# Split of two resident weight loads by partition, and a group of small copies before the output stores on the sync queue

A Trainium2 kernel in raw Bass, reviewed for correctness before it was run.

## The reference

~~~python
import math
import jax, jax.numpy as jnp
from jax import lax
import numpy as np
D_MODEL = 1024
BATCH = 1
SEQ = 256
DEPTH = 2
N_MIXERS = 3
N_ATTN_LAYERS = len(range(0, DEPTH, N_MIXERS))
N_CONV_LAYERS = len(range(1, DEPTH, N_MIXERS))
N_SGU_LAYERS = len(range(2, DEPTH, N_MIXERS))
ATTN_HEADS = 8
ATTN_HEAD_DIM = D_MODEL // (2 * ATTN_HEADS)
Q_BLOCK = 128
REL_BUCKETS = 32
REL_MAX_DIST = 128
CONV_WIDTH = 3
SGU_CHUNK = 128
SGU_GROUPS = 8
SGU_GROUP_DIM = D_MODEL // SGU_GROUPS
PEER_HEADS = 8
PEER_NKEYS = 128
PEER_EXPERTS = PEER_NKEYS * PEER_NKEYS
PEER_KEY_DIM = 256
PEER_HALF = PEER_KEY_DIM // 2
PEER_TOPK = 16
PEER_TOKEN_BLOCK = 128
EPS = 1e-6
kernel_name = "hybrid_diffattn_shortconv_gmlp_peer"
F32 = jnp.float32
def rmsnorm(x, g):
    xf = x.astype(F32)
    y = xf * lax.rsqrt(jnp.mean(xf * xf, axis=-1, keepdims=True) + EPS)
    return (y * g.astype(F32)).astype(x.dtype)
def rel_bucket(dist):
    n = jnp.maximum(dist, 0)
    max_exact = REL_BUCKETS // 2
    nf = jnp.maximum(n, 1).astype(F32)
    large = max_exact + (jnp.log(nf / max_exact) / math.log(REL_MAX_DIST / max_exact)
                         * (REL_BUCKETS - max_exact)).astype(jnp.int32)
    large = jnp.minimum(large, REL_BUCKETS - 1)
    return jnp.where(n < max_exact, n, large)
def lambda_init_fn(layer_idx):
    return 0.8 - 0.6 * math.exp(-0.3 * layer_idx)
def diff_attention(h, w_qkv, q_gain, k_gain, lam_q1, lam_k1, lam_q2, lam_k2, sub_gain, w_o,
                   rel_bias, lam_init):
    B, S, D = h.shape
    H, DH = ATTN_HEADS, ATTN_HEAD_DIM
    qkv = h @ w_qkv
    q = rmsnorm(qkv[..., :D].reshape(B, S, H, 2, DH), q_gain)
    k = rmsnorm(qkv[..., D:2 * D].reshape(B, S, H, 2, DH), k_gain)
    v = qkv[..., 2 * D:].reshape(B, S, H, 2 * DH)
    lam = (jnp.exp(jnp.sum(lam_q1.astype(F32) * lam_k1.astype(F32)))
           - jnp.exp(jnp.sum(lam_q2.astype(F32) * lam_k2.astype(F32))) + lam_init)
    scale = DH ** -0.5
    pos = jnp.arange(S, dtype=jnp.int32)
    outs = []
    for blk in range(S // Q_BLOCK):
        start = blk * Q_BLOCK
        end = start + Q_BLOCK
        dist = pos[start:end, None] - pos[None, :end]
        bias = jnp.transpose(rel_bias[rel_bucket(dist)], (2, 0, 1)).astype(F32)
        logits = (jnp.einsum('bqhmd,bkhmd->bhmqk', q[:, start:end], k[:, :end]).astype(F32) * scale
                  + bias[None, :, None])
        logits = jnp.where(dist >= 0, logits, -jnp.inf)
        p = jax.nn.softmax(logits, axis=-1)
        attn = (p[:, :, 0] - lam * p[:, :, 1]).astype(v.dtype)
        outs.append(jnp.einsum('bhqk,bkhe->bqhe', attn, v[:, :end]))
    o = jnp.concatenate(outs, axis=1)
    o = rmsnorm(o, sub_gain) * (1.0 - lam_init)
    return o.reshape(B, S, D) @ w_o
def short_conv(h, w_in, conv_w, w_out):
    D = h.shape[-1]
    bcx = h @ w_in
    b_gate, c_gate, xin = bcx[..., :D], bcx[..., D:2 * D], bcx[..., 2 * D:]
    z = c_gate * xin
    zc = lax.conv_general_dilated(z, conv_w[:, None, :].astype(z.dtype), window_strides=(1,),
                                  padding=[(CONV_WIDTH - 1, 0)],
                                  dimension_numbers=('NWC', 'WIO', 'NWC'),
                                  feature_group_count=D)
    return (b_gate * zc) @ w_out
def spatial_gating_mlp(h, w_in, v_gain, w_s, b_s, w_out):
    B, S, D = h.shape
    z = jax.nn.gelu(h @ w_in)
    u, v = z[..., :D], rmsnorm(z[..., D:], v_gain)
    v = v.reshape(B, S // SGU_CHUNK, SGU_CHUNK, SGU_GROUPS, SGU_GROUP_DIM)
    mask = jnp.tril(jnp.ones((SGU_CHUNK, SGU_CHUNK), dtype=bool))
    w = jnp.where(mask[None], w_s, 0.0).astype(v.dtype)
    sv = (jnp.einsum('gts,bnsgc->bntgc', w, v)
          + jnp.transpose(b_s, (1, 0))[None, None, :, :, None])
    return (u * sv.reshape(B, S, D)) @ w_out
def peer_ffn(h, w_q, sub_keys, u_tab, v_tab):
    B, S, D = h.shape
    T = B * S
    xt = h.reshape(T, D)
    q = (xt @ w_q).reshape(T, PEER_HEADS, 2, PEER_HALF)
    s = jnp.einsum('thpd,hpkd->thpk', q, sub_keys).astype(F32)
    s_top, i_top = lax.top_k(s, PEER_TOPK)
    cand = (s_top[:, :, 0, :, None] + s_top[:, :, 1, None, :]).reshape(T, PEER_HEADS, -1)
    cand_idx = (i_top[:, :, 0, :, None] * PEER_NKEYS + i_top[:, :, 1, None, :]).reshape(T, PEER_HEADS, -1)
    best, pos = lax.top_k(cand, PEER_TOPK)
    idx = jnp.take_along_axis(cand_idx, pos, axis=-1)
    gates = jax.nn.softmax(best, axis=-1)
    def expert_block(args):
        xb, ib, gb = args
        act = jnp.einsum('chkd,cd->chk', u_tab[ib], xb)
        act = (jax.nn.gelu(act.astype(F32)) * gb).astype(xb.dtype)
        return jnp.einsum('chk,chkd->cd', act, v_tab[ib])
    nb = T // PEER_TOKEN_BLOCK
    out = lax.map(expert_block, (xt.reshape(nb, PEER_TOKEN_BLOCK, D),
                                 idx.reshape(nb, PEER_TOKEN_BLOCK, PEER_HEADS, PEER_TOPK),
                                 gates.reshape(nb, PEER_TOKEN_BLOCK, PEER_HEADS, PEER_TOPK)))
    return out.reshape(B, S, D)
def setup_inputs(seed: int = 0) -> dict:
    key = jax.random.key(seed)
    ks = iter(jax.random.split(key, 32))
    D = D_MODEL
    NA, NC, NS = N_ATTN_LAYERS, N_CONV_LAYERS, N_SGU_LAYERS
    DH = ATTN_HEAD_DIM
    def nrm(shape, scale):
        return jax.random.normal(next(ks), shape, F32) * scale
    return {
        "x": nrm((BATCH, SEQ, D), 1.0),
        "rel_bias": nrm((REL_BUCKETS, ATTN_HEADS), 0.5),
        "norm_mix": 1.0 + nrm((DEPTH, D), 0.02),
        "norm_ffn": 1.0 + nrm((DEPTH, D), 0.02),
        "attn_w_qkv": nrm((NA, D, 3 * D), D ** -0.5),
        "attn_q_gain": 1.0 + nrm((NA, DH), 0.02),
        "attn_k_gain": 1.0 + nrm((NA, DH), 0.02),
        "attn_lam_q1": nrm((NA, DH), 0.1),
        "attn_lam_k1": nrm((NA, DH), 0.1),
        "attn_lam_q2": nrm((NA, DH), 0.1),
        "attn_lam_k2": nrm((NA, DH), 0.1),
        "attn_sub_gain": 1.0 + nrm((NA, 2 * DH), 0.02),
        "attn_w_o": nrm((NA, D, D), D ** -0.5),
        "conv_w_in": nrm((NC, D, 3 * D), D ** -0.5),
        "conv_w": nrm((NC, CONV_WIDTH, D), CONV_WIDTH ** -0.5),
        "conv_w_out": nrm((NC, D, D), D ** -0.5),
        "sgu_w_in": nrm((NS, D, 2 * D), D ** -0.5),
        "sgu_v_gain": 1.0 + nrm((NS, D), 0.02),
        "sgu_w_s": nrm((NS, SGU_GROUPS, SGU_CHUNK, SGU_CHUNK), SGU_CHUNK ** -0.5),
        "sgu_b_s": 1.0 + nrm((NS, SGU_GROUPS, SGU_CHUNK), 0.02),
        "sgu_w_out": nrm((NS, D, D), D ** -0.5),
        "peer_w_q": nrm((DEPTH, D, PEER_HEADS * PEER_KEY_DIM), D ** -0.5),
        "peer_keys": nrm((DEPTH, PEER_HEADS, 2, PEER_NKEYS, PEER_HALF), PEER_HALF ** -0.5),
        "peer_u": nrm((DEPTH, PEER_EXPERTS, D), D ** -0.5),
        "peer_v": nrm((DEPTH, PEER_EXPERTS, D), 0.25),
    }
def reference(x, rel_bias, norm_mix, norm_ffn,
              attn_w_qkv, attn_q_gain, attn_k_gain, attn_lam_q1, attn_lam_k1, attn_lam_q2,
              attn_lam_k2, attn_sub_gain, attn_w_o,
              conv_w_in, conv_w, conv_w_out,
              sgu_w_in, sgu_v_gain, sgu_w_s, sgu_b_s, sgu_w_out,
              peer_w_q, peer_keys, peer_u, peer_v):
    h = x
    for i in range(DEPTH):
        m, j = i % N_MIXERS, i // N_MIXERS
        hn = rmsnorm(h, norm_mix[i])
        if m == 0:
            y = diff_attention(hn, attn_w_qkv[j], attn_q_gain[j], attn_k_gain[j],
                               attn_lam_q1[j], attn_lam_k1[j], attn_lam_q2[j], attn_lam_k2[j],
                               attn_sub_gain[j], attn_w_o[j], rel_bias, lambda_init_fn(i))
        elif m == 1:
            y = short_conv(hn, conv_w_in[j], conv_w[j], conv_w_out[j])
        else:
            y = spatial_gating_mlp(hn, sgu_w_in[j], sgu_v_gain[j], sgu_w_s[j], sgu_b_s[j],
                                   sgu_w_out[j])
        h = h + y
        h = h + peer_ffn(rmsnorm(h, norm_ffn[i]), peer_w_q[i], peer_keys[i], peer_u[i], peer_v[i])
    return h
_drawn_inputs = setup_inputs
def setup_inputs(seed=0):
    import zlib
    import numpy as np
    out = dict(_drawn_inputs(seed))
    spreads = {}
    factors = {'attn_lam_q2': 2.799, 'attn_lam_k2': 5.201, 'attn_lam_k1': 2.87}
    for name, (base, spread) in spreads.items():
        noise = np.random.default_rng([zlib.crc32(name.encode()), seed]).standard_normal(out[name].shape)
        drawn = base * np.exp(spread * noise) if base else spread * noise
        out[name] = __import__('jax').numpy.asarray(drawn.astype(out[name].dtype))
    for name, factor in factors.items():
        out[name] = (out[name] * factor).astype(out[name].dtype)
    return out
~~~

## The kernel before

This version passed the check below.

Parts that the change does not touch are left out, as marked.

~~~python
import math
from contextlib import ExitStack
import numpy as np
import concourse.bass as bass
from concourse import mybir
F32 = mybir.dt.float32
U32 = mybir.dt.uint32
ALU = mybir.AluOpType
ACT = mybir.ActivationFunctionType
AX = mybir.AxisListType
P = 128
D = 1024
SEQ = 256
DEPTH = 2
KT = D // P
HEADS = 8
DH = 64
BUCKETS = 32
MAX_DIST = 128
PH = 8
TOPK = 16
NKEYS = 128
EXPERTS = NKEYS * NKEYS
SLOTS = PH * TOPK
RING = 8
WINDOWS = DEPTH * (SEQ // P)
ALL = WINDOWS * SLOTS
CHUNK = 512
EPS = 1e-6
LAM_INIT = 0.8 - 0.6 * math.exp(-0.3 * 0)
LOW = -3.0e38
MASKED = -1.0e30
def bucket_of_distance():
    dist = P + np.arange(P)[:, None] - np.arange(SEQ)[None, :]
    n = np.maximum(dist, 0)
    exact = BUCKETS // 2
    nf = np.maximum(n, 1).astype(np.float32)
    large = exact + (np.log(nf / exact) / math.log(MAX_DIST / exact) * (BUCKETS - exact)).astype(np.int32)
    row = np.where(n < exact, n, np.minimum(large, BUCKETS - 1))
    return np.where(dist < 0, BUCKETS, row)
CONSTS = {}
for _name, _size in (("ident", P), ("iota", TOPK), ("gain_mix", DEPTH * KT), ("gain_ffn", DEPTH * KT), ("qk_gain", 2),
                     ("sub_gain", 1), ("taps", 3 * KT), ("lam", 4 * DH)):
    CONSTS[_name] = (sum(size for _, size in CONSTS.values()), _size)
CONST_COLUMNS = sum(size for _, size in CONSTS.values())
def steady_of(n):
    start = (n - 1) * SLOTS
    return {name: start + at for name, at in AT[n].items()}
AT = (
    {},
    dict(q0=12, k0=22, q1=30, k1=56,
         logits0=24, bias0=25, max0=29, exp0=30, diff0=34, turn0=37, values0=40,
         logits1=58, bias1=59, max1=63, exp1=64, diff1=68, turn1=71, values1=74,
         norm0=45, norm1=76, gain=54, y0=49, y1=80, out00=68, out10=72, out01=82, out11=86, h0=86, f0=87, h1=90, f1=91, scale=91,
         wq0=94, wq1=104, wq2=120, wq3=134),
    dict(x=3, in2=8, in4=16, in3=24, in5=32, in0=40, in1=48, z0=26, z1=42, turn_z0=27, turn_z1=43, turn_g0=49, turn_g1=57,
         conv0=30, conv1=46, gain=20, times0=55, times1=59, out00=62, out10=66, out01=70, out11=74, h0=74, f0=75, h1=78, f1=79,
         scale=79, wq0=84, wq1=98, wq2=152, wq3=176),
    dict(x=3, in2=8, in4=16, in5=32, in3=40, in0=56, in1=64, z0=26, z1=50, turn_z0=27, turn_z1=51, turn_g0=65, turn_g1=73,
         conv0=30, conv1=54, gain=20, times0=67, times1=75, out00=68, out10=73, out01=77, out11=81, h0=81, f0=82, h1=85, f1=86,
         scale=86, wq0=88, wq1=106, wq2=132, wq3=156),
)
SECOND_HEAD = 0
FIRST_NORM = 8
LATE_RANK_PROJECT = {1: 0, 2: 25, 3: 51}
HALF = KT // 2
RANK_PIECES = {(0, 1): 2, (0, 2): 2, (0, 3): 1, (1, 0): 2}
LATE_IN_PROJECT = {2: 9, 1: 17, 5: 33, 3: 43}
SHARED = {(1, "in", 0), (1, "in", 4), (1, "in", 5), (1, "out", 0), (1, "wq", 3),
          (3, "in", 2), (3, "in", 5), (3, "out", 0), (3, "wq", 2), (3, "wq", 3)}
PARTS = 2
DEEP = KT // PARTS
def pieces(n, c):
    return RANK_PIECES.get((n, c), 1)
def gates_from(n, c):
    return 15 // pieces(n, c) + 1
class Pool:
    def __init__(self, banks, written, read):
        self.banks, self.written, self.read = banks, written, read
        self.number = {}
    def begin(self, key):
        self.number[key] = len(self.number)
    def bank(self, key):
        return self.banks[self.number[key] % 2]
    def read_sem(self, key):
        return self.read[self.number[key] % 2]
    def written_sem(self, key):
        return self.written[self.number[key] % 2]
    def times(self, key):
        return self.number[key] // 2
def along(sides, slot):
    for side in sides:
        while side["due"] is not None and side["due"] <= slot:
            side["due"] = next(side["steps"], None)
def begun(*steps):
    return [{"steps": s, "due": 0} for s in steps]
def build(nc, consts, x_rows, x_cols, bias_rows, ffn_rows, w_qkv, w_o, conv_w_in, conv_w_out, peer_w_q, peer_keys, peer_uv, out):
    with ExitStack() as ctx:
        def sb(name, shape, dt=F32):
            return ctx.enter_context(nc.sbuf_tensor(name, shape, dt))
        def psum(name):
            return ctx.enter_context(nc.psum_tensor(name, [P, 512], F32))
        def sem(name):
            return ctx.enter_context(nc.semaphore(name))
        h = sb("h", [P, 2, D])
        xf = sb("xf", [P, 2, D])
        xT = sb("xT", [P, KT, P])
        xT1 = xf[:, 1, :].rearrange("p (k t) -> p k t", k=KT)
        const = sb("const", [P, CONST_COLUMNS])
        def of_const(name):
            at, size = CONSTS[name]
            return const[:, at:at + size]
        ident, iota = of_const("ident"), of_const("iota")
        gain_mix, gain_ffn = of_const("gain_mix"), of_const("gain_ffn")
        qk_gain, sub_gain, taps = of_const("qk_gain"), of_const("sub_gain"), of_const("taps")
        lam4 = of_const("lam").rearrange("p (i d) -> p i d", i=4)
        ring = sb("ring", [P, RING, 2 * D])
        stream = sb("stream", [P, KT * CHUNK])
        kept = sb("kept", [P, 2, KT * CHUNK])
        rows = sb("rows", [P, 3 * D])
        rows1 = sb("rows1", [P, 2 * D])
# ... lines 122 to 134 left out
        qT = sb("qT", [P, 4, P])
        keysT = sb("keysT", [P, 2 * PH, NKEYS])
        score = sb("score", [P, 2, 4, NKEYS])
        pick = sb("pick", [P, 4 * TOPK, TOPK])
        cand = pick[:, 0:2 * TOPK, :].rearrange("p (j a) c -> p j a c", j=2)
        top = sb("top", [P, 2 * PH, TOPK])
        top_i = sb("top_i", [P, 2 * PH, TOPK], U32)
        top_f = sb("top_f", [P, 2 * PH, TOPK])
        best = sb("best", [P, PH, TOPK])
        best_e = sb("best_e", [P, 2, TOPK])
        best_s = sb("best_s", [P, 2])
        pos = sb("pos", [P, 2, TOPK], U32)
        pos2 = sb("pos2", [P, 2, 2, TOPK], U32)
        pos_f = sb("pos_f", [P, 2, 2, TOPK])
        row_f = sb("row_f", [P, 2, 2, TOPK])
        idx_f = sb("idx_f", [P, 2, TOPK])
        idx = sb("idx", [P, 2 * SLOTS], U32)
        gates = sb("gates", [P, 2 * SLOTS])
        stat = sb("stat", [P, 8])
        total = sb("total", [P, 1])
        root = sb("root", [P, 8])
        root_t = sb("root_t", [P, 8])
        scale_mix = sb("scale_mix", [P, WINDOWS])
        scale_ffn = sb("scale_ffn", [P, WINDOWS])
        mx = sb("mx", [P, 2, 8])
        sums = sb("sums", [P, 2, 8])
        lam_s = sb("lam_s", [P, 2])
        neg_lam = sb("neg_lam", [P, 1])
        gains = sb("gains", [P, 2])
        dots = sb("dots", [P, RING])
        gelu = sb("gelu", [P, RING])
        weight = sb("weight", [P, RING])
        diag = sb("diag", [P, RING, P])
        acc = [psum("acc0"), psum("acc1")]
        def pool_of(name, banks=None):
            return Pool(banks or [psum(f"{name}0"), psum(f"{name}1")], [sem(f"{name}_written{i}") for i in range(2)],
                        [sem(f"{name}_read{i}") for i in range(2)])
        pp, tt, ss, ff = pool_of("pp"), pool_of("tt"), pool_of("ss"), pool_of("ff", acc)
        x_in = [sem("x_in0"), sem("x_in1")]
        x_cols_in = [sem("x_cols_in0"), sem("x_cols_in1")]
        x_first_in = sem("x_first_in")
        const_in = sem("const_in")
        bias_in = sem("bias_in")
        gain_in = sem("gain_in")
        keys_in = sem("keys_in")
        w_in = {place: sem(f"w_in{place}") for place in range(2, 9)}
        w_first_in = [sem("w_first_in0"), sem("w_first_in1")]
        part_in = [sem(f"part_in{i}") for i in range(PARTS)]
        part_used = sem("part_used")
        v_first_used = sem("v_first_used")
        x_scaled = sem("x_scaled")
        mix_scaled = sem("mix_scaled")
        ffn_scaled = sem("ffn_scaled")
        h_ready = sem("h_ready")
        h_finished = sem("h_finished")
        gains_made = sem("gains_made")
        lam_sum = sem("lam_sum")
        lam_exp = sem("lam_exp")
        q_normed = sem("q_normed")
        k_normed = sem("k_normed")
        logit_max = sem("logit_max")
        exps = sem("exps")
        attn_ready = sem("attn_ready")
        y_ready = sem("y_ready")
        yT_ready = sem("yT_ready")
        z_ready = sem("z_ready")
        score_used = sem("score_used")
        idx_ready = sem("idx_ready")
        best_ready = sem("best_ready")
        best_exp = sem("best_exp")
        uv_in = [sem(f"uv_in{i}") for i in range(RING)]
        dot_done = sem("dot_done")
        gelu_done = sem("gelu_done")
        weight_ready = sem("weight_ready")
        diag_ready = sem("diag_ready")
        v_used = sem("v_used")
        acc_read = sem("acc_read")
        out_done = sem("out_done")
        dve_step = sem("dve_step")
        out_dram = out.rearrange("a (b p) d -> (a b) p d", p=P)
        uv_dram = peer_uv.rearrange("l e d -> (l e) d")
        in_dram = [w_qkv[0], conv_w_in[0]]
        out_w_dram = [w_o[0], conv_w_out[0]]
        STREAM = 0
        places = {STREAM: stream[:, :], 6: spare[:, :], 7: kept[:, 0, :], 8: kept[:, 1, :]}
        for i in range(4):
            places[2 + i] = ring[:, 2 * i:2 * i + 2, :].rearrange("p r d -> p (r d)")
        loads = [(0, "in", 0, 4), (0, "in", 2, 5), (0, "in", 1, STREAM), (0, "in", 3, 3), (0, "in", 4, 2), (0, "in", 5, 7),
                 (0, "out", 0, 8), (0, "out", 1, STREAM), (0, "wq", 0, 5), (0, "wq", 1, STREAM)]
        loads += [(1, "in", 2, STREAM), (1, "in", 1, STREAM), (0, "wq", 2, STREAM), (1, "in", 3, STREAM), (0, "wq", 3, 7),
                  (1, "out", 1, STREAM), (1, "wq", 0, STREAM), (1, "wq", 1, STREAM), (1, "wq", 2, STREAM)]
        loads += [(2, "in", 2, 6), (2, "out", 0, 8), (2, "in", 4, STREAM), (2, "in", 5, 7), (2, "in", 3, STREAM), (2, "in", 0, STREAM),
                  (2, "in", 1, STREAM), (2, "out", 1, STREAM), (2, "wq", 0, STREAM), (2, "wq", 1, STREAM)]
        loads += [(3, "in", 4, STREAM), (2, "wq", 2, 6), (3, "in", 3, STREAM), (2, "wq", 3, 7), (3, "in", 0, STREAM), (3, "in", 1, STREAM),
                  (3, "out", 1, STREAM), (3, "wq", 0, STREAM), (3, "wq", 1, STREAM)]
        held_at = {}
        for place in places:
            for i, load in enumerate(load for load in loads if load[3] == place):
                held_at[load[:3]] = place, i
        def ring_at(s):
            return (2, 3, 6, 7, 4, 5, 0, 1)[s % RING]
        def slot(s):
            return ring[:, ring_at(s), :], uv_in[ring_at(s)], 16 * (s // RING + 1)
        def in_order(n):
            return sorted(range(6), key=lambda c: AT[n][f"in{c}"])
        def values_pool(n):
            return ss if n else ff
        def query_rows(n, c):
            if n == 0 and c < 3:
                return rows[:, 0:CHUNK] if c == 0 else rows[:, CHUNK:2 * CHUNK]
            return rows1[:, c % 2 * CHUNK:(c % 2 + 1) * CHUNK]
        def mixed_rows(n, c):
            if n == 0:
                return rows[:, c * CHUNK:(c + 1) * CHUNK] if c < 3 else rows1[:, 0:CHUNK]
            return rows1[:, c * CHUNK:(c + 1) * CHUNK]
        def held(n, what, c):
            return held_at[(n - 1 if (n, what, c) in SHARED else n, what, c)]
        def weights(n, what, c):
            place, before = held(n, what, c)
            return places[place].rearrange("p (k n) -> p k n", k=KT)
        def copied(eng, pool, *keys):
            for key in keys:
                eng.wait_ge(pool.read_sem(key), pool.times(key) + 1)
        def written(eng, pool, key):
            eng.wait_ge(pool.written_sem(key), pool.times(key) + 1)
        block = ctx.enter_context(nc.Block())
        @block.tensor
        def _(pe):
            def take(pool, key):
                pool.begin(key)
                if pool.times(key):
                    pe.wait_ge(pool.read_sem(key), pool.times(key))
                return pool.bank(key)
            def wait_weights(n, what, c, k):
                place, before = held(n, what, c)
                if place == STREAM:
                    if k % DEEP == 0:
                        pe.wait_ge(part_in[k // DEEP], 16 * (before + 1))
                elif k == 0:
                    pe.wait_ge(w_in[place], 16 * (before + 1))
            def project_part(pool, n, what, c, src, ks, columns=slice(0, CHUNK), part=""):
                by_row = weights(n, what, c)
                width = columns.stop - columns.start
                key = (n, what + part, c)
                if ks[0] == 0:
                    take(pool, key)
                bank = pool.bank(key)
                for k in ks:
                    wait_weights(n, what, c, k)
                    mm = nc.tensor.matmul(bank[:, 0:width], src[:, k, :], by_row[:, k, columns], start=(k == 0), stop=(k == KT - 1))
                    if k == KT - 1:
                        mm.then_inc(pool.written_sem(key), 1)
                    elif k % DEEP == DEEP - 1 and held(n, what, c)[0] == STREAM:
                        mm.then_inc(part_used, 1)
            def project(pool, n, what, c, src, at, ks=range(KT)):
                for i, k in enumerate(ks):
                    yield at + i
                    project_part(pool, n, what, c, src, (k,))
            def transpose4(key, tiles):
                bank = take(tt, key)
                for j, tile in enumerate(tiles):
                    t = nc.tensor.transpose(bank[:, j * P:(j + 1) * P], tile, ident)
                t.then_inc(tt.written_sem(key), 1)
            def tiles(src, first, count=4):
                return [src[:, (first + j) * P:(first + j + 1) * P] for j in range(count)]
            def turn_qk(n, what, c):
                pe.wait_ge(q_normed if what == "q" else k_normed, 2 * n + c + 1)
                transpose4((n, what, c), tiles(mixed_rows(n, c if what == "q" else 2 + c), 0))
            def logits(n, pair):
                nk = (n + 1) * P
                for m in range(2):
                    key = (n, "logits", 2 * pair + m)
                    bank = take(ss, key)
                    for i in range(2):
                        mm = nc.tensor.matmul(bank[:, i * SEQ:i * SEQ + nk], qTa[m * DH:(m + 1) * DH, 2 * pair + i, :],
                                              kTh[m * DH:(m + 1) * DH, 2 * pair + i, 0:nk], start=True, stop=True)
                    mm.then_inc(ss.written_sem(key), 1)
            def turn_attention(n, c, kb):
                pe.wait_ge(attn_ready, 2 * n + c + 1)
                transpose4((n, "attn", 2 * c + kb), [attn[:, i, kb * P:(kb + 1) * P] for i in range(4)])
            def mix_values(n, c):
                copied(pe, tt, *((n, "attn", 2 * c + kb) for kb in range(n + 1)))
                for m in range(n + 1):
                    copied(pe, ff if m and c == 0 else pp, (m, "in", 4 + c))
                bank = take(values_pool(n), (n, "values", c))
                for i in range(4):
                    head = 4 * c + i
                    for kb in range(n + 1):
                        mm = nc.tensor.matmul(bank[:, i * P:(i + 1) * P], aT[:, kb, i, :],
                                              vrows[:, kb, head * P:(head + 1) * P], start=(kb == 0), stop=(kb == n))
# ... lines 325 to 328 left out
            def turn_h(n, what, c):
                if what == "f":
                    pe.wait_ge(h_ready, 2 * n + c + 1)
                else:
                    pe.wait_ge(h_finished, 2 * (n - 2) + c + 1)
                transpose4((n, what, c), tiles(h[:, n % 2, :], 4 * c))
# ... lines 335 to 345 left out
            def front():
# ... lines 347 to 352 left out
                for k in every:
                    if k == 2:
                        pe.wait_ge(w_first_in[1], 16)
                    if k == 4:
                        pe.wait_ge(x_scaled, 2)
                        pe.wait_ge(w_in[4], 16)
                    mm = nc.tensor.matmul(bank[:, :], xT[:, k, :], by_row[:, k, :], start=(k == 0), stop=(k == KT - 1))
                mm.then_inc(pp.written_sem((0, "in", 0)), 1)
# ... lines 361 to 471 left out
            def turn_gated(n):
                at = steady_of(n)
                for what, first in (("z", KT), ("g", 0)):
                    for c in range(2):
                        yield at[f"turn_{what}{c}"]
                        if what == "z":
                            pe.wait_ge(z_ready, 2 * (n - 2) + c + 1)
                        else:
                            copied(pe, pp, (n, "in", c))
                        transpose4((n, what, c), tiles(rows, first + 4 * c))
            def add_expert(s):
# ... lines 483 to 490 left out
                for half in range(2):
                    mm = nc.tensor.matmul(acc[half][:, :], diag[:, s % RING, :], row[:, D + half * 512:D + (half + 1) * 512],
                                          start=(k == 0), stop=(k == SLOTS - 1))
                    if s == ALL - 1 and half == 0:
                        mm.then_inc(v_first_used, 1)
                mm.then_inc(v_used, 1)
            front()
            sides = begun(late(1), late_input(2), turn_late("q", 0), late_input(1), turn_late("k", 0), attention(0), late(2),
                          turn_late("q", 1), late_input(5), late_input(3), turn_late("k", 1), late(3), turn_mixed(0), attention(1), turn_mixed(1),
                          output(1), turn_output(1), *(experts(1, c) for c in range(4)))
            for n in (2, 3):
                sides += begun(gated_input(n), turn_gated(n), output(n), turn_output(n), *(experts(n, c) for c in range(4)))
            for s in range(ALL):
                if s > 1:
                    add_expert(s - 2)
                along(sides, s)
            add_expert(ALL - 2)
            add_expert(ALL - 1)
        @block.sync
        def _(sp):
            def matrix_of(n, what, c):
                return {"in": in_dram[n // 2], "out": out_w_dram[n // 2], "wq": peer_w_q[n // 2]}[what][c]
            def last_reader(n, what, c):
                if (n + 1, what, c) in SHARED:
                    n = n + 1
                return n, "wqb" if (n, what, c) == (0, "wq", 0) else what, c
            def load_first():
                place, columns = places[held(0, "in", 0)[0]], matrix_of(0, "in", 0)
                sp.dma_start(xT[:, 0:4, :].rearrange("p k t -> p (k t)"), x_cols[0][:, 0:4 * P]).then_inc(x_first_in, 16)
                sp.dma_start(place[:, 0:2 * CHUNK], columns[:, 0:2 * CHUNK]).then_inc(w_first_in[0], 16)
                sp.dma_start(xT[:, 4:KT, :].rearrange("p k t -> p (k t)"), x_cols[0][:, 4 * P:]).then_inc(x_cols_in[0], 16)
                sp.dma_start(place[:, 2 * CHUNK:4 * CHUNK], columns[:, 2 * CHUNK:4 * CHUNK]).then_inc(w_first_in[1], 16)
                sp.dma_start(place[:, 4 * CHUNK:], columns[:, 4 * CHUNK:]).then_inc(w_in[4], 16)
            def load_stream(n, what, c, before, previous):
                size = DEEP * CHUNK
                for part in range(PARTS):
                    if previous is not None and part < PARTS - 1:
                        sp.wait_ge(part_used, (PARTS - 1) * (before - 1) + part + 1)
                    elif previous is not None:
                        written(sp, pp, last_reader(*previous))
                    sp.dma_start(stream[:, part * size:(part + 1) * size],
                                 matrix_of(n, what, c)[:, part * size:(part + 1) * size]).then_inc(part_in[part], 16)
            load_first()
            previous = {}
            for n, what, c, place in loads:
                if place == STREAM:
                    load_stream(n, what, c, held(n, what, c)[1], previous.get(place))
                elif (n, what, c) != (0, "in", 0):
                    if place in previous:
                        written(sp, pp, last_reader(*previous[place]))
                    elif place == 6:
                        sp.wait_ge(logit_max, 4)
                        written(sp, values_pool(1), (1, "values", 1))
                    sp.dma_start(places[place], matrix_of(n, what, c)).then_inc(w_in[place], 16)
                previous[place] = n, what, c
            for b in range(2):
                for c in range(2 - b):
                    sp.wait_ge(h_finished, 2 * (2 + b) + c + 1)
                    sp.dma_start(out_dram[b][:, c * CHUNK:(c + 1) * CHUNK], h[:, b, c * CHUNK:(c + 1) * CHUNK]).then_inc(out_done, 16)
            sp.wait_ge(out_done, 64)
        @block.gpsimd
        def _(pool):
            for n in range(WINDOWS):
                for k in range(SLOTS):
                    s = n * SLOTS + k
                    if s == 0:
                        pool.wait_ge(idx_ready, 1)
                    elif s == TOPK // 2:
                        pool.wait_ge(idx_ready, 2)
                    elif k % TOPK == 0:
                        pool.wait_ge(idx_ready, s // TOPK + 2)
                    if s < RING:
                        if ring_at(s) < 2:
                            written(pool, ff, (1, "in", 4))
                        elif ring_at(s) < 4:
                            written(pool, pp, (0, "in", 3))
                        elif ring_at(s) < 6:
                            written(pool, ff, (1, "in", 0))
                        else:
                            written(pool, pp, (0, "wqb", 0))
                    else:
                        pool.wait_ge(v_used, s - RING + 1)
                    dst, landed, _ = slot(s)
                    at = s % (2 * SLOTS)
                    nc.gpsimd.indirect_dma_start(dst, None, uv_dram, bass.IndirectOffsetOnAxis(idx[:, at:at + 1], 0)).then_inc(landed, 16)
        @block.scalar
        def _(act):
            def copy(pool, key, dst, scale=1.0):
                written(act, pool, key)
                width = 1
                for size in dst.shape[1:]:
                    width *= size
                src = pool.bank(key)[:, 0:width]
                if len(dst.shape) == 3:
                    src = src.rearrange("p (a c) -> p a c", a=dst.shape[1])
                nc.scalar.activation(dst, src, ACT.Copy, scale=scale).then_inc(pool.read_sem(key), 1)
            def copy_scaled(key, dst, columns):
                written(act, tt, key)
                for j in range(4):
                    ins = nc.scalar.activation(dst[:, j, :], tt.bank(key)[:, j * P:(j + 1) * P], ACT.Copy, scale=columns[:, j:j + 1])
                ins.then_inc(tt.read_sem(key), 1)
            def copy_in(pool, n, c):
                if n < 2:
                    dst = mixed_rows(n, c) if c < 4 else vrows[:, n, (c - 4) * CHUNK:(c - 3) * CHUNK]
                else:
                    dst = rows[:, c * CHUNK:(c + 1) * CHUNK]
                act.wait_ge(mix_scaled, n + 1)
                copy(pool, (n, "in", c), dst, scale_mix[:, n:n + 1])
            def copy_qk(n, what, c):
                if what == "q":
                    copy(tt, (n, "q", c), qTa[:, 4 * c:4 * c + 4, :], gains[:, 0:1])
                else:
                    copy(tt, (n, "k", c), kTh[:, 4 * c:4 * c + 4, n * P:(n + 1) * P], qk_gain[:, 1:2])
            def exponentials(n, c, first, count):
                nk = (n + 1) * P
                at = c * P if n == 0 else 0
                act.wait_ge(logit_max, 2 * n + c + 1)
                for i in range(first, first + count):
# ... lines 609 to 616 left out
            def copy_f(n, c):
                if n and c == 0:
                    written(act, pp, (n - 1, "wq", 3))
                first = n // 2 * KT + 4 * c
                copy_scaled((n, "f", c), xT[:, 4 * c:4 * c + 4, :], gain_ffn[:, first:first + 4])
# ... lines 622 to 627 left out
            def copy_scores(n, c, part="", js=range(2)):
                if 4 * n + c >= 2:
                    act.wait_ge(score_used, 4 * n + c - 1)
                key = (n, "score" + part, c)
                written(act, ss, key)
                first, last = 2 * js[0], 2 * js[0] + 2 * len(js)
                src = ss.bank(key)[:, first * P:last * P].rearrange("p (a c) -> p a c", c=P)
# ... lines 635 to 638 left out
            def front():
                act.dma_start(const[:, :], consts).then_inc(const_in, 16)
                act.dma_start(h[:, 0, :], x_rows[0]).then_inc(x_in[0], 16)
                act.wait_ge(w_in[5], 16)
                act.dma_start(bias[:, :, :], bias_rows).then_inc(bias_in, 16)
                act.dma_start(xT1.rearrange("p k t -> p (k t)"), x_cols[1]).then_inc(x_cols_in[1], 16)
# ... lines 645 to 667 left out
                copy_y(0, 1)
                written(act, pp, (0, "in", 5))
                copy_f(0, 0)
                copy_f(0, 1)
# ... lines 672 to 717 left out
            def new_gain(n):
                yield steady_of(n)["gain"]
                if n == 1:
                    written(act, pp, (1, "in", 5))
                    written(act, pp, (1, "in", 3))
                else:
                    act.wait_ge(dot_done, SLOTS * (n - 1))
                act.dma_start(xf[:, n % 2, :], ffn_rows[n // 2:n // 2 + 1, :].partition_broadcast(P)).then_inc(gain_in, 16)
            def new_keys():
                yield steady_of(1)["wq3"] + 14
                written(act, ss, (1, "score", 3))
                act.dma_start(keysT[:, :, :].rearrange("p a k -> p (a k)"), peer_keys[1]).then_inc(keys_in, 16)
            def experts(n, c):
                at = steady_of(n)[f"wq{c}"]
                yield from rank(n, c, at, at + 13)
            def gated_input(n):
                at = steady_of(n)
                for c in range(2):
                    yield at["x"] + c + 1
                    if c == 0 and n == 3:
                        written(act, pp, (2, "in", 1))
                    first = n // 2 * KT + 4 * c
                    copy_scaled((n, "x", c), xTm[:, 4 * c:4 * c + 4, :], gain_mix[:, first:first + 4])
# ... lines 741 to 752 left out
            def weigh(s):
# ... lines 754 to 760 left out
                if s >= RING:
                    act.wait_ge(v_used, s - RING + 1)
                nc.scalar.activation(diag[:, r, :], ident, ACT.Copy, scale=weight[:, r:r + 1]).then_inc(diag_ready, 1)
            front()
# ... lines 765 to 767 left out
            for n in (2, 3):
                sides += begun(gated_input(n), turn_gated(n), new_gain(n), output(n), *(experts(n, c) for c in range(4)))
            for s in range(ALL):
                weigh(s)
                along(sides, s)
# ... lines 773 to 775 left out
        def _(dve):
# ... lines 777 to 781 left out
            def rsqrt_of_mean(count, dim, y):
                v, t = stat[:, 0:count] if count > 1 else total[:, :], root_t[:, 0:count]
                link(nc.vector.tensor_scalar(v, v, 1.0 / dim, EPS, ALU.mult, ALU.add))
                link(nc.vector.tensor_scalar(y.bitcast(U32), v.bitcast(U32), 1, None, ALU.logical_shift_right))
                link(nc.vector.tensor_scalar(y.bitcast(U32), y.bitcast(U32), -1.0, float(0x5F3759DF), ALU.mult, ALU.add))
                link(nc.vector.tensor_scalar(v, v, -0.5, None, ALU.mult))
                for _ in range(3):
                    if count == 1:
                        link(nc.vector.scalar_tensor_tensor(out=t, in0=v, scalar=y, in1=y, op0=ALU.mult, op1=ALU.mult))
                    else:
                        link(nc.vector.tensor_tensor(t, v, y, ALU.mult))
                        link(nc.vector.tensor_tensor(t, t, y, ALU.mult))
# ... lines 794 to 822 left out
            def norm_qk(pool, n, c):
                copied(dve, pool, (n, "in", c))
                src = mixed_rows(n, c).rearrange("p (c d) -> p c d", d=DH)
                if (n, c) == (1, 3):
                    written(dve, tt, (1, "attn", 1))
                square_groups(src, 8, DH, scratch[:, 0:CHUNK])
                yield
                rsqrt_of_mean(8, DH, root[:, 0:8])
                yield
                link(nc.vector.tensor_tensor(src, src, root[:, 0:8].unsqueeze(2).to_broadcast([P, 8, DH]), ALU.mult))
                dve.sem_inc(q_normed if c < 2 else k_normed, 1)
            def add_bias(n, bank_no):
                nk = (n + 1) * P
# ... lines 836 to 838 left out
                c = pair // 2
                at = c * P if n == 0 else 0
                written(dve, ss, key)
                src = ss.bank(key)[:, :].rearrange("p (i k) -> p i k", i=2)[:, :, 0:nk]
                row = 4 * (pair % 2) + m
# ... lines 844 to 846 left out
            def negative_max(n, c):
                nk = (n + 1) * P
                at = c * P if n == 0 else 0
                link(nc.vector.tensor_reduce(mx[:, c, :], ex[:, :, at:at + nk], AX.X, ALU.max))
                link(nc.vector.tensor_scalar(mx[:, c, :], mx[:, c, :], -1.0, None, ALU.mult))
                dve.sem_inc(logit_max, 1)
            def difference(n, c):
                nk = (n + 1) * P
                at = c * P if n == 0 else 0
                dve.wait_ge(exps, 8 * (2 * n + c + 1))
                link(nc.vector.reciprocal(sums[:, c, :], sums[:, c, :]))
# ... lines 858 to 863 left out
                if c:
                    written(dve, tt, (n, "attn", 2 * (c - 1) + n))
                for i in range(4):
                    ins = nc.vector.scalar_tensor_tensor(out=attn[:, i, 0:nk], in0=ex[:, 2 * i, at:at + nk], scalar=sums[:, c, 2 * i:2 * i + 1],
# ... lines 868 to 870 left out
            def norm_values(n, c):
                copied(dve, values_pool(n), (n, "values", c))
                o3 = rows[:, c * CHUNK:(c + 1) * CHUNK].rearrange("p (h d) -> p h d", h=4)
                if n:
                    written(dve, tt, (n, "attn", 2 * c + 1))
                square_groups(o3, 4, P, scratch[:, D + CHUNK:2 * D] if n == 0 else scratch[:, 0:CHUNK])
                yield
                rsqrt_of_mean(4, P, root[:, 0:4])
# ... lines 879 to 881 left out
            def add_output(n, c):
                key = (n, "out", c)
                written(dve, pp, key)
                hh = h[:, n % 2, c * CHUNK:(c + 1) * CHUNK]
                link(nc.vector.tensor_tensor(hh, hh, pp.bank(key)[:, :], ALU.add))
# ... lines 887 to 1107 left out
            def convolve(n):
# ... lines 1109 to 1112 left out
                for c in range(2):
                    kk = slice(4 * c, 4 * c + 4)
                    for w in range(3):
# ... lines 1116 to 1118 left out
                        tap = taps[:, w * KT + 4 * c:w * KT + 4 * c + 4].unsqueeze(2).to_broadcast([P, 4, P])
                        link(nc.vector.tensor_tensor((t if w else a)[:, kk, :], zT[:, kk, b * P + w:b * P + w + P], tap, ALU.mult))
                        if w:
                            yield at[f"conv{c}"] + 2 * w + 1
# ... lines 1123 to 1129 left out
            def finish(n):
                b = n % 2
                yield SLOTS * (n + 1) + 1
                if n == WINDOWS - 1:
                    dve.wait_ge(v_first_used, 1)
                else:
                    dve.wait_ge(v_used, SLOTS * (n + 1))
                for c in range(2):
                    if n == WINDOWS - 1 and c == 1:
                        dve.wait_ge(v_used, ALL)
                    hh = h[:, b, c * CHUNK:(c + 1) * CHUNK]
                    link(nc.vector.tensor_tensor(hh, hh, acc[c][:, :], ALU.add))
# ... lines 1142 to 1152 left out
            for n in (2, 3):
                sides += begun(gated_input(n), convolve(n), output(n), *(experts(n, c) for c in range(4)))
            for s in range(ALL):
                dot(s)
                along(sides, s)
# ... lines 1158 to 1164 left out
def laid_out(inputs):
# ... lines 1166 to 1168 left out
    parts = dict(ident=np.eye(P, dtype=np.float32), iota=np.tile(np.arange(TOPK, dtype=np.float32), (P, 1)),
# ... lines 1170 to 1172 left out
                 lam=np.tile(np.concatenate([inputs[f"attn_lam_{name}"][0] for name in ("q1", "k1", "q2", "k2")]), (P, 1)))
    return dict(
        consts=np.concatenate([parts[name] for name in CONSTS], axis=1),
        x_rows=x, x_cols=x.reshape(SEQ // P, P, KT, P).transpose(0, 3, 2, 1).reshape(SEQ // P, P, D),
        bias_rows=bias.transpose(0, 2, 1), ffn_rows=inputs["norm_ffn"],
# ... lines 1178 to 1181 left out
def kernel(**inputs):
# ... lines 1183 to 1186 left out
    for name, a in laid_out({name: np.asarray(a) for name, a in inputs.items()}).items():
        a = np.ascontiguousarray(a)
        arrays[f"in_{name}_dram"] = a
        args.append(nc.dram_tensor(f"in_{name}_dram", a.shape, mybir.dt.from_np(a.dtype), kind="ExternalInput").ap())
    out = nc.dram_tensor("out_0_dram", (1, SEQ, D), F32, kind="ExternalOutput").ap()
# ... lines 1192 to 1195 left out
~~~

## The change

The change moves two resident weight loads, `(2, "in", 2)` and `(2, "out", 0)`, off the full 16-way DMA spread. Each goes out as a 120-partition transfer followed by an 8-partition transfer, and each remainder has its own semaphore. Near the end of the kernel, once the weights in `kept[:, 1, :]` are spent, the sync queue also issues fifteen small copies of 1 to 15 partitions with distinct widths. Each has its own completion semaphore, and the results of the kernel are meant to stay the same.

~~~diff
--- before.py
+++ after.py
@@ -67,8 +67,10 @@
 RANK_PIECES = {(0, 1): 2, (0, 2): 2, (0, 3): 1, (1, 0): 2}
 LATE_IN_PROJECT = {2: 9, 1: 17, 5: 33, 3: 43}
 SHARED = {(1, "in", 0), (1, "in", 4), (1, "in", 5), (1, "out", 0), (1, "wq", 3),
           (3, "in", 2), (3, "in", 5), (3, "out", 0), (3, "wq", 2), (3, "wq", 3)}
+FIFTEEN = {(2, "in", 2), (2, "out", 0)}
+MOST = 120
 PARTS = 2
 DEEP = KT // PARTS
 def pieces(n, c):
     return RANK_PIECES.get((n, c), 1)
@@ -180,8 +182,10 @@
         w_in = {place: sem(f"w_in{place}") for place in range(2, 9)}
         w_first_in = [sem("w_first_in0"), sem("w_first_in1")]
         part_in = [sem(f"part_in{i}") for i in range(PARTS)]
         part_used = sem("part_used")
+        rest_in = {(2, "in", 2): sem("rest_in0"), (2, "out", 0): sem("rest_in1")}
+        small_in = [sem("small_in%d" % i) for i in range(1, 16)]
         v_first_used = sem("v_first_used")
         x_scaled = sem("x_scaled")
         mix_scaled = sem("mix_scaled")
         ffn_scaled = sem("ffn_scaled")
@@ -271,8 +275,10 @@
                     if k % DEEP == 0:
                         pe.wait_ge(part_in[k // DEEP], 16 * (before + 1))
                 elif k == 0:
                     pe.wait_ge(w_in[place], 16 * (before + 1))
+                    if (n, what, c) in FIFTEEN:
+                        pe.wait_ge(rest_in[(n, what, c)], 16)
             def project_part(pool, n, what, c, src, ks, columns=slice(0, CHUNK), part=""):
                 by_row = weights(n, what, c)
                 width = columns.stop - columns.start
                 key = (n, what + part, c)
@@ -540,14 +546,24 @@
                         written(sp, pp, last_reader(*previous[place]))
                     elif place == 6:
                         sp.wait_ge(logit_max, 4)
                         written(sp, values_pool(1), (1, "values", 1))
-                    sp.dma_start(places[place], matrix_of(n, what, c)).then_inc(w_in[place], 16)
+                    if (n, what, c) in FIFTEEN:
+                        sp.dma_start(places[place][0:MOST, :], matrix_of(n, what, c)[0:MOST, :]).then_inc(w_in[place], 16)
+                        sp.dma_start(places[place][MOST:P, :], matrix_of(n, what, c)[MOST:P, :]).then_inc(rest_in[(n, what, c)], 16)
+                    else:
+                        sp.dma_start(places[place], matrix_of(n, what, c)).then_inc(w_in[place], 16)
                 previous[place] = n, what, c
+            written(sp, pp, (3, "out", 0))
+            sp.wait_ge(v_used, ALL - 5)
+            for i in range(1, 16):
+                sp.dma_start(kept[0:i, 1, 0:16 + i], consts[0:i, 0:16 + i]).then_inc(small_in[i - 1], 16)
             for b in range(2):
                 for c in range(2 - b):
                     sp.wait_ge(h_finished, 2 * (2 + b) + c + 1)
                     sp.dma_start(out_dram[b][:, c * CHUNK:(c + 1) * CHUNK], h[:, b, c * CHUNK:(c + 1) * CHUNK]).then_inc(out_done, 16)
+            for i in range(1, 16):
+                sp.wait_ge(small_in[i - 1], 16)
             sp.wait_ge(out_done, 64)
         @block.gpsimd
         def _(pool):
             for n in range(WINDOWS):
~~~

## The check

The check is the build for the chip, then a run in the instruction-level simulator with its race detector on. The run must end, and the outputs must be finite and agree with the reference within bounds. The ways it can end:

A. it passes
B. a data race: two accesses to the same memory (SBUF, PSUM or DRAM) that nothing orders, a PSUM bank conflict among them
C. a semaphore race: a wait that different increments can meet, or an increment or clear that is not ordered with a wait and can change what the wait sees
D. deadlock or hang: instructions wait on each other for ever, whether the build finds the cycle, the simulator stops, or the run times out
E. NaN or inf turns up in an output or on the way
F. wrong values: finite, but they differ from the reference by more than the check allows
G. a read of memory that was never written or still holds another tile's data, or an access out of bounds
H. the build refuses the kernel: no space, an operand or instruction that the hardware rules do not allow, or a check of the builder such as low-precision accumulation
I. the chip stops the program with an error

## The review, before the run

**Small copies into `kept` (least trusted).** The loop issues `sp.dma_start(kept[0:i, 1, 0:16 + i], consts[0:i, 0:16 + i])` for i = 1 to 15, with no wait inside it.
- Copy 1 writes partition 0, columns 0 to 16. Copy 2 writes partitions 0 and 1, columns 0 to 17. Copy 15 writes partitions 0 to 14, columns 0 to 30.
- Every destination contains all the earlier ones. Partition 0, columns 0 to 16 is written fifteen times.
- The waits on `small_in` come only after all fifteen copies and the three output stores have been issued. They order completion against the end of the kernel, not one copy against the next.
- All fifteen are on the SP queue. The Trainium skill's "DMA: Bandwidth & Descriptors" says that sharing a queue or engine does not order two DMAs' writes, and that only waiting on the first one's full completion count does.
- The overlapping bytes are equal, because both sides use the same index ranges of `consts`, so values cannot go wrong. A race detector compares accesses rather than values, and these are unordered write-write pairs. The open question is whether it credits queue order.

**Small copies against earlier users of `kept[:, 1, :]`.** Place 8 holds `(2, "out", 0)`, which `(3, "out", 0)` shares. `written(sp, pp, (3, "out", 0))` waits for the last matmul that reads it, and window 2's read is earlier in PE order. No later load goes to place 8. The visible code has no other view of `kept`, though a few declarations are left out. Safe.

**Split loads.**
- Partitions 0 to 119 and 120 to 127 are disjoint and together cover the place.
- Both transfers follow the existing guards: `logit_max` and the values pool for place 6, and `last_reader` for place 8.
- PE waits for both: `w_in[place]` at `16 * (before + 1)`, which is 16 for place 6 and 32 for place 8, then `rest_in[...]` at 16.
- The shared window-3 keys are not in `FIFTEEN`, but PE has already passed the window-2 waits in program order.
- The next load into place 6, `(2, "wq", 2)`, waits for `(3, "in", 2)`, which is after both halves landed and were read.
- Every projection starts at k = 0, so the wait is not skipped.

**Semaphore counts.** Each `rest_in` and each `small_in` receives one increment of 16 and is waited on at 16. `out_done` still sums to 64. The new waits on `v_used` and `pp` use increments that come only from PE, in order. About 74 semaphores become about 91, below the 256 on the core, of which some are reserved.

**Deadlock.** `sp.wait_ge(v_used, ALL - 5)` needs 507 of 512. The visible work leading to it on PE, ACT, DVE and GpSimd waits for nothing that SP issues after its loads. The stores of `h[:, 0, :]` are delayed, but nothing waits for them except the end of the kernel.

**Output stores.** `h_finished` still guards each one, and the rows of block 0 are not rewritten in window 3. Safe.

**Build and bounds.** `consts` has 459 columns and at most 31 are read. Partition 120 as a start concerns only DMA operands. Dtypes match and the last dimension is contiguous. The descriptor count is tiny.

**Uninitialised reads and numerics.** `consts` is an input, and nothing reads the small copies back. The matmul operands are the same bytes as before.

The split is well guarded. The nested, concurrent destinations are the one suspicion that no line closes.

Chances: A 30%, B 61%, C 2%, D 2%, E 0.5%, F 1%, G 1%, H 2%, I 0.5%.

Forecast: B.

## The result

The version failed with a data race.

~~~text
RaceCondition: Single-core race (core 0)
WRITE(kept) without proper synchronization with prior op WRITE(kept) that updates small_in1 to 16, but this WRITE only waited on small_in1 >= 0. Both are SDMA packets (numbered per (queue, engine) ring, over the whole run, in the order their producers registered them): prior is packets on HWDGE queue of SP (qSPDynamicHW) engines 0 (#69 on engine 0); current is packets on HWDGE queue of SP (qSPDynamicHW) engines 0,1 (#70 on engine 0): same ring (engine 0), but no packet from #69 up to (not including) #70 carries DMB or WB, and a bit on the later packet itself orders nothing before it. Remedy: D [cut]
Prior Instruction I-3306 :  SP DMACopy wait:S[v_used]>=507 out=[dt.float32@kept_set+4096:[[8192, 1], [1, 17]]] in=[dt.float32@in_consts_dram_set:[[1, 1], [1, 17]]] queue=qSPDynamicHW mode=Copy oob_is_err=True cce_op=AluOpType.bypass single_packet=False ant_dge_precooked=True  update:S[small_in1]+=16
Current Instruction I-3307 :  SP DMACopy out=[dt.float32@kept_set+4096:[[8192, 2], [1, 18]]] in=[dt.float32@in_consts_dram_set:[[459, 2], [1, 18]]] queue=qSPDynamicHW mode=Copy oob_is_err=True cce_op=AluOpType.bypass single_packet=False ant_dge_precooked=True  update:S[small_in2]+=16
~~~

## The repair

A later version passed the same check. Against the failing version:

~~~diff
--- before.py
+++ after.py
@@ -550,19 +550,19 @@
                     if (n, what, c) in FIFTEEN:
                         sp.dma_start(places[place][0:MOST, :], matrix_of(n, what, c)[0:MOST, :]).then_inc(w_in[place], 16)
                         sp.dma_start(places[place][MOST:P, :], matrix_of(n, what, c)[MOST:P, :]).then_inc(rest_in[(n, what, c)], 16)
                     else:
                         sp.dma_start(places[place], matrix_of(n, what, c)).then_inc(w_in[place], 16)
                 previous[place] = n, what, c
             written(sp, pp, (3, "out", 0))
             sp.wait_ge(v_used, ALL - 5)
             for i in range(1, 16):
-                sp.dma_start(kept[0:i, 1, 0:16 + i], consts[0:i, 0:16 + i]).then_inc(small_in[i - 1], 16)
+                sp.dma_start(kept[0:i, 1, 64 * i:64 * i + 16 + i], consts[0:i, 0:16 + i]).then_inc(small_in[i - 1], 16)
             for b in range(2):
                 for c in range(2 - b):
                     sp.wait_ge(h_finished, 2 * (2 + b) + c + 1)
                     sp.dma_start(out_dram[b][:, c * CHUNK:(c + 1) * CHUNK], h[:, b, c * CHUNK:(c + 1) * CHUNK]).then_inc(out_done, 16)
             for i in range(1, 16):
                 sp.wait_ge(small_in[i - 1], 16)
             sp.wait_ge(out_done, 64)
         @block.gpsimd
         def _(pool):
~~~

## Why

**The fault.** The loop added near the end of the sync block issues fifteen copies with no wait between them:

`sp.dma_start(kept[0:i, 1, 0:16 + i], consts[0:i, 0:16 + i]).then_inc(small_in[i - 1], 16)`

Every destination starts at partition 0, column 0 of `kept[:, 1, :]` and grows with `i`. Each one therefore contains all the earlier ones.

**How the message comes about.** A partition row of `kept` holds 2 × 4096 = 8192 elements, so the base of `kept[:, 1, :]` is `kept_set+4096`.
- Instruction I-3306 writes `[[8192, 1], [1, 17]]`, which is one partition of 17 elements. That is the trip i = 1, and it carries the only wait before the loop that the message shows, `S[v_used]>=507` (`ALL - 5` = 507). It updates `small_in1`.
- Instruction I-3307 writes `[[8192, 2], [1, 18]]`, which is the trip i = 2. It carries no wait and updates `small_in2`.
- The two share 17 elements of partition 0. SP had not waited for `small_in1` to reach 16, so the tool reports that this write "only waited on small_in1 >= 0".

The message also deals with the shared queue. The first copy uses engine 0 and the second engines 0 and 1, so both have packets on SP's engine 0 ring, #69 and #70. The tool does not count the shared ring as order here: no packet from #69 up to, but not including, #70 carries DMB or WB, and a bit on the later packet would order nothing before it. The waits on `small_in` do exist, but they stand after all fifteen copies and the output stores. They make the kernel's end wait for the copies and put no order between the copies.

**The repair.** It changes one line, the destination, to `kept[0:i, 1, 64 * i:64 * i + 16 + i]`. Copy 1 now writes columns 64 to 80, copy 2 columns 128 to 145, and copy 15 columns 960 to 990. The widest copy is 31 columns against a pitch of 64, and the last column is far below 4096. No two copies share a byte, so they need no order and may still all be in flight together. This cures the race by removing the conflicting accesses. It adds no wait and changes no setting.

Everything else in the change stayed as it was in the version that passed: the 120 + 8 partition split with `rest_in`, the `written(sp, pp, (3, "out", 0))` guard, the `v_used` wait, and the final `small_in` waits. None of them caused the failure.

**What is not settled.** The tool stopped at the first pair. By the code, all 105 pairs of the fifteen copies overlap, but no run reports the other pairs. Waiting on `small_in[i - 1]` inside the loop would also order them, at the cost of running them one after another; that variant is not run. The remedy text of the message is cut.

## On a chip

By the code no harm to the output is to be expected: all fifteen copies put the same `consts` bytes at any shared address, and nothing in the printed code reads them afterwards, so the landing order does not matter here. The missing order itself is real, since the Trainium skill's "DMA: Bandwidth & Descriptors" says a shared engine or queue does not order two DMAs' writes; with differing data, the final bytes would depend on it. No chip run is shown.

## The review in hindsight

The review forecast B and named the right line. The step that decided it was writing out the regions for i = 1, 2 and 15 and seeing that "Every destination contains all the earlier ones", then noting that the `small_in` waits come only after everything has been issued.

It also separated equal values from ordered accesses: "A race detector compares accesses rather than values". That kept it from passing the code because the bytes agree.

It left 30% on a pass, and the question it named as open was whether the detector credits queue order. The run answers that for two writes: two writing packets on one ring, with no barrier between them, count as unordered. The semaphore, split-load and reuse checks found no fault, which agrees with the later version passing with those lines unchanged.

## What to carry to other kernels

When a loop issues several DMAs without waiting between trips, write out the destination range of each trip and check that no two trips that can be in flight together overlap; separate semaphores waited on only at the end do not order the trips against each other. A shared queue and ring does not order two writes either, and equal data does not excuse the overlap to the race detector. If the copies are meant to be in flight together, give each its own region, with a pitch larger than the widest copy.
